# A change to a kernel

A Trainium2 kernel in raw Bass. Each change is traced through the code before it is run; then its result is given, and at the end why.

## The inputs

From the reference program:

~~~python
D_MODEL = 1024
BATCH = 1
SEQ = 256
DEPTH = 1
DEC_BATCH = 8
DEC_SEQ = 1
PAST_LEN = 2048
PAGE_SIZE = 128
CONV_CH = 384
CONV_WIDTH = 31
DIL_GROUPS = ((128, 1), (512, 4), (2048, 16))
DIL_HPG = 4
DIL_HEAD_DIM = 32
DIL_HEADS = 12
DIL_WIDTH = 384
MOBA_HEADS = 4
MOBA_HEAD_DIM = 64
MOBA_WIDTH = 256
MOBA_BLOCK = 256
MOBA_TOP_K = 3
MOBA_Q_CHUNK = 32
FF_HIDDEN = 4 * D_MODEL
N_BRANCH = 3
REL_BUCKETS = 32
REL_MAX_EXACT = 16
REL_MAX_DIST = 2048
N_ATT_HEADS = DIL_HEADS + MOBA_HEADS
NORM_EPS = 1e-6
IN_COLS = 2 * CONV_CH + 3 * DIL_WIDTH + 3 * MOBA_WIDTH + N_BRANCH * D_MODEL
kernel_name = 'gated_parallel_conv_dilated_moba_decoder_step'
F32 = jnp.float32
~~~

The reference program's inputs, by name, type and shape:

~~~text
x_prompt: float32 [1, 256, 1024]
x_sample: float32 [8, 1, 1024]
state_conv: float32 [1, 8, 30, 384]
state_dil_k0: float32 [1, 8, 128, 4, 32]
state_dil_v0: float32 [1, 8, 128, 4, 32]
state_dil_k1: float32 [1, 8, 512, 4, 32]
state_dil_v1: float32 [1, 8, 512, 4, 32]
state_dil_k2: float32 [1, 8, 2048, 4, 32]
state_dil_v2: float32 [1, 8, 2048, 4, 32]
cache_k: float32 [1, 160, 128, 4, 64]
cache_v: float32 [1, 160, 128, 4, 64]
page_table: int32 [8, 16]
rel_bias: float32 [32, 16]
norm_mix_g: float32 [1, 1024]
w_in: float32 [1, 1024, 5760]
b_gate: float32 [1, 3072]
conv_w: float32 [1, 31, 384]
conv_b: float32 [1, 384]
conv_ln_g: float32 [1, 384]
conv_ln_b: float32 [1, 384]
w_conv_out: float32 [1, 384, 1024]
dil_qn_g: float32 [1, 32]
dil_kn_g: float32 [1, 32]
w_dil_out: float32 [1, 128, 1024]
moba_qn_g: float32 [1, 64]
moba_kn_g: float32 [1, 64]
w_moba_out: float32 [1, 256, 1024]
w_out: float32 [1, 1024, 1024]
norm_ffn_g: float32 [1, 1024]
w_ff1: float32 [1, 1024, 4096]
w_ff2: float32 [1, 4096, 1024]
~~~

## The kernel

This version passes the check below. Parts that the changes do not touch are left out, as marked.

~~~python
from contextlib import ExitStack
import concourse.bass as bass
import numpy as np
from concourse import mybir
F32 = mybir.dt.float32
F32R = mybir.dt.float32r
I32 = mybir.dt.int32
U32 = mybir.dt.uint32
ALU = mybir.AluOpType
ACT = mybir.ActivationFunctionType
AX = mybir.AxisListType
P = 128
D = 1024
KD = D // P
SEQ, NS = 256, 8
T = SEQ + NS
C, KC, TAPS = 384, 3, 31
HALO = TAPS - 1
GROUPS = ((128, 1), (512, 4), (2048, 16))
NG, HPG, DH = 3, 4, 32
# ... lines 21 to 29 left out
TW = SEQ + P - 1
# ... lines 31 to 53 left out
POFF, _n = {}, 0
for _k, _w in (("g_mix", KD), ("g_ffn", KD), ("b_gate", 3 * KD), ("conv_w", KC * TAPS), ("conv_b", KC),
               ("ln_g", KC), ("ln_b", KC), ("dqn", 1), ("dkn", 1), ("mqn", 1), ("mkn", 1)):
    POFF[_k] = (_n, _n + _w)
    _n += _w
NPARAM = _n
# ... lines 60 to 64 left out
def shape_constants():
    c = np.zeros((P, NCONST), np.float32)
    p = np.arange(P)
    def put(name, a):
        lo, hi = OFF[name]
        c[:a.shape[0], lo:hi] = a.reshape(a.shape[0], hi - lo)
# ... lines 71 to 105 left out
def build_layer(nc, A, O):
    base = -(-nc.sbuf_base // 32) * 32
    room = nc.sbuf_usable_end - base
    scratch = nc.dram_tensor("bias_rows", [16, TW], F32).ap()
    with ExitStack() as ctx:
# ... lines 111 to 120 left out
        def sem(name):
            return ctx.enter_context(nc.semaphore(name))
        xT = sb("xT", [P, KD, T])
        const = sb("const", [P, NCONST])
        param = sb("param", [P, NPARAM])
        squ = sb("squ", [P, 2, T])
        rx = sb("rx", [P, T])
# ... lines 128 to 141 left out
        uext = sb("uext", [P, KC, HALO + SEQ])
        usx = sb("usx", [P, KC, NS, TAPS])
        ca = sb("ca", [P, KC, T])
        cb = sb("cb", [P, KC, T])
        csq = sb("csq", [P, KC, T], at=uext_at)
# ... lines 147 to 169 left out
        bias = sb("bias", [P, 92])
# ... lines 171 to 217 left out
        ps = ctx.enter_context(nc.psum_tensor("ps", [P, 8, 512], F32))
        def cst(name, rows=P):
            return const[0:rows, OFF[name][0]:OFF[name][1]]
        def par(name, k=0):
            return param[:, POFF[name][0] + k:POFF[name][0] + k + 1]
        ident, ones = cst("ident"), cst("ones")
        ps_s1 = ps[:, 4:6, :].rearrange("p a b -> p (a b)")
        first_in, const_in, page_in, hot_in, small_in, state_in = (sem(n) for n in (
            "first_in", "const_in", "page_in", "hot_in", "small_in", "state_in"))
        unit_in = [sem(f"unit_in{u}") for u in range(3)]
        x_in = [sem(f"x_in{t}") for t in range(3)]
        w_in = [sem(f"w_in{s}") for s in range(3)]
        wo_in = [sem(f"wo_in{s}") for s in range(2)]
        kv_in = [sem(f"kv_in{s}") for s in range(3)]
        e_in = [sem(f"e_in{s}") for s in range(2)]
        fw_in = [sem(f"fw_in{s}") for s in range(4)]
        rows_out, sv_in = sem("rows_out"), sem("sv_in")
        tab_clear, tab_in = sem("tab_clear"), sem("tab_in")
        stored, conv_stored, copied, y_stored = sem("stored"), sem("conv_stored"), sem("copied"), sem("y_stored")
        x_squared, x_std, x_scaled, h_turned, h_ready = (sem(n) for n in (
            "x_squared", "x_std", "x_scaled", "h_turned", "h_ready"))
        x_turned, x_out_dve, x_out_act = sem("x_turned"), sem("x_out_dve"), sem("x_out_act")
        rows_made, bias_made, bias_copied = sem("rows_made"), sem("bias_made"), sem("bias_copied")
        idx_ready = sem("idx_ready")
        whi_ready, wlo_ready, hin_hi, m_hi = sem("whi_ready"), sem("wlo_ready"), sem("hin_hi"), sem("m_hi")
        m_sum, inv_ready = sem("m_sum"), sem("inv_ready")
        z_done, z_evac = sem("z_done"), sem("z_evac")
        sq_ready, ms_done, std_done, qn_done = sem("sq_ready"), sem("ms_done"), sem("std_done"), sem("qn_done")
        rstd_done, expanded = sem("rstd_done"), sem("expanded")
# ... lines 247 to 253 stand in the diff
        route_ready, route_dot, sel_ready, sel_turned, selT_ready, sel_spread, sel_read = (sem(n) for n in (
            "route_ready", "route_dot", "sel_ready", "sel_turned", "selT_ready", "sel_spread", "sel_read"))
        mc_ready, mc_turned, dg_ready, max_spread, sub_ready, exp_done, sum_ready, den_dot, den_read = (
            sem(n) for n in ("mc_ready", "mc_turned", "dg_ready", "max_spread", "sub_ready", "exp_done",
                             "sum_ready", "den_dot", "den_read"))
        pvd_done, pvm_done, so_ready = sem("pvd_done"), sem("pvm_done"), sem("so_ready")
        vo_ready, vt_done, vd_copied = sem("vo_ready"), sem("vt_done"), sem("vd_copied")
        mean_done, xc_ready, csq_ready, var_done, cstd, cy_ready, cyn, csg, cact_ready = (sem(n) for n in (
            "mean_done", "xc_ready", "csq_ready", "var_done", "cstd", "cy_ready", "cyn", "csg", "cact_ready"))
        score_done, l_ready, p_exp, p_ready, pt_done, pt_evac, o_done, o_evac = (sem(n) for n in (
            "score_done", "l_ready", "p_exp", "p_ready", "pt_done", "pt_evac", "o_done", "o_evac"))
        gate_ready, br_done, br_read, m_ready = sem("gate_ready"), sem("br_done"), sem("br_read"), sem("m_ready")
        wo_done, x1_ready, x1_squared, x1_added, x1_summed, x1_std = (sem(n) for n in (
            "wo_done", "x1_ready", "x1_squared", "x1_added", "x1_summed", "x1_std"))
        h_hi, h_lo = sem("h_hi"), sem("h_lo")
        hi_ready, lo_ready, ff_done, bank_free = (sem(n) for n in (
            "hi_ready", "lo_ready", "ff_done", "bank_free"))
        ahi_ready, ra_ready, a_ready = sem("ahi_ready"), sem("ra_ready"), sem("a_ready")
        y_added, y_turned, y_evac = sem("y_added"), sem("y_turned"), sem("y_evac")
# ... lines 273 to 289 left out
        NAT = ([("q", U_MQ + t, 384 + P * t) for t in range(2)] + [("k", U_MK + t, 384 + P * t) for t in range(2)]
               + [("v", U_MV + t, 384 + P * t) for t in range(2)] + [("q", U_DQ + t, P * t) for t in range(3)]
               + [("v", U_DV + t, P * t) for t in range(3)] + [("k", U_DK + t, P * t) for t in range(3)]
               + [("s", t, 0) for t in range(3)] + [("u", t, P * t) for t in range(3)])
        N_V, N_U = 10, 16
        IT_SK, IT_V, ITEMS = NS, NS + 1, 2 * NS + 1
        SLOT = [0, 1, 2, 0, 1, 2, 0, 1] + [0] + [1, 0] * 4
        kv_parts = [1] * 8 + [3] + [1] * 8
        kv_arrived = [16 * sum(kv_parts[k] for k in range(s + 1) if SLOT[k] == SLOT[s]) for s in range(ITEMS)]
        SPREAD_BANK = [4, 4, 5, 5] * 2 + [6, 4, 5, 6, 4, 5, 6, 4]
        SPREAD_WAITS = [0] * 4 + [2, 2, 4, 4] + [0, 6, 8, 9, 10, 11, 12, 13]
        NAT_AT = {3.5: (0, 1), 10: (2, 3), 11: (4,), 12: (5,), 15: (6, 7), 17: (8,), 18: (9,), 19: (10, 11),
                  20: (12,), 21: (13, 14), 21.5: (15, 16), 22: (17,), 22.5: (18,), 23: (19,), 25: (20,)}
        SPREAD_AT = {4: (0, 1, 2, 3), 13: (4, 5), 17: (6, 7), 26: (8, 9, 10), 27: (11, 12, 13), 28: (14, 15)}
        SCORES_AT = {30.5: 0, 34: 1, 37.5: 2, 41: 3}
        EXP_AT = {32: 0, 35: 1, 39: 2, 42: 3}
        TURN_AT = {33.5: 0, 36.5: 1, 40.5: 2, 43.5: 3}
        VALUES_AT = {35: 0, 38.5: 1, 42.5: 2}
        NEW_AT, ROUTE_AT, TURN_SEL_AT, SPREAD_SEL_AT, TURN_MAX_AT, SPREAD_MAX_AT, EXPS_AT = 24, 26, 27, 28, 30, 31, 31
# ... lines 309 to 314 stand in the diff
        state = [(A[f"state_dil_k{g}"], A[f"state_dil_v{g}"], O[f"dk{g}_s"], O[f"dv{g}_s"]) for g in range(3)]
        def raw_unit(u, low=False):
            if u < NU:
                part = raw3(u // 3, rawlo if low else raw)
            else:
                part = out_part((u - NU) // 3, wo_lo if low else wo_raw)
            return part[:, :, u % 3 * P:(u % 3 + 1) * P]
        def weights1(slot, u):
            return fraw[slot][:, :].rearrange("p (k n) -> p k n", n=2 * P)[:, :, u * P:(u + 1) * P]
        def weights2(slot, u):
            return fraw[slot][:, u * D:(u + 1) * D].rearrange("p (k n) -> p k n", n=P)
        block = ctx.enter_context(nc.Block())
        def spread_bank(n):
            half = n % 2 * MW if n < NS else 0
            return ps[:, SPREAD_BANK[n], half:half + (MW if n < NS else 384)]
# ... lines 330 to 336 stand in the diff
            return (7, 6, 7)[q - BATCHES[BATCH[q]][0]]
        def reversed_tiles(ap):
            return ap.rearrange("p (t c) -> p t c", c=P)[:, :, ::-1]
        def load_bias(eng, h):
            src = bass.AP(scratch.tensor, h * TW, [[1, P], [HPG * TW, 4], [1, 256]])
            eng.dma_start(ebias[:, h % 2], src).then_inc(e_in[h % 2], 16)
        @block.sync
        def _(sp):
            xp = A["x_prompt"].rearrange("b (t p) d -> p (b t) d", p=P)
            sp.dma_start(xnat[0:NS, 2, :], A["x_sample"].rearrange("b t d -> (b t) d")).then_inc(x_in[2], 16)
            for t in range(2):
                sp.dma_start(xnat[:, t], xp[:, t]).then_inc(x_in[t], 16)
            def load(c):
                if c >= 3:
                    last = c - 3
                    if last < 15:
                        sp.wait_ge(z_done, 3 * last + 3)
                    if c == BR0:
                        sp.wait_ge(pvd_done, 1)
# ... lines 356 to 377 left out
            def copy_state(n):
                for g in (1, 2):
                    w = GROUPS[g][0]
                    for src, dst in ((state[g][0], state[g][2]), (state[g][1], state[g][3])):
                        a = src.rearrange("l n w h e -> (l n) (w h e)")[bass.ds(n, 1), P:w * P]
                        b = dst.rearrange("l n w h e -> (l n) (w h e)")[bass.ds(n, 1), 0:(w - 1) * P]
                        sp.dma_start(b, a).then_inc(copied, 16)
            for c in list(range(BR0)) + [BR1, BR0, WO0]:
# ... lines 386 to 391 left out
                if c == 10:
                    sp.wait_ge(nat_evac, N_V)
                    for g, (w, _) in enumerate(GROUPS):
                        t0 = 0 if w > P else 1
                        for src, o in ((knat, O[f"dk{g}_p"]), (vnat, O[f"dv{g}_p"])):
                            sp.dma_start(o.rearrange("l b (t p) h e -> p (l b t) (h e)", p=P),
                                         src[:, t0:2, g * P:(g + 1) * P]).then_inc(stored, 16)
# ... lines 399 to 401 left out
                    for src, o in ((knat, O["k_p"]), (vnat, O["v_p"])):
                        sp.dma_start(o.rearrange("l b (t p) h e -> p (l b t) (h e)", p=P),
                                     src[:, :, 384:640]).then_inc(stored, 16)
# ... lines 405 to 407 left out
                if c == 11:
                    sp.wait_ge(nat_evac, N_U)
# ... lines 410 to 417 left out
                if c == 14:
                    sp.wait_ge(z_done, 39)
                    for g, (w, dil) in enumerate(GROUPS):
                        src = state[g][1].rearrange("l n (i d) h e -> i d (l n) (h e)", d=dil)
                        sp.dma_start(stv[:, g], src[:, 0]).then_inc(sv_in, 16)
# ... lines 423 to 428 left out
            def load_ff(i, s, second):
                if second:
                    c = i * 4 + s
                    src = w2_v[:, (s % 2) * 16:(s % 2) * 16 + 16, bass.ds(i * 256 + (s // 2) * P, P)]
                    sp.dma_start(fraw[s][:, :].rearrange("p (k n) -> p k n", n=P), src).then_inc(fw_in[s], 16)
                else:
                    src = w1_v[:, :, bass.ds(i * 1024 + s * 256, 256)]
                    sp.dma_start(fraw[s][:, :].rearrange("p (k n) -> p k n", n=256), src).then_inc(fw_in[s], 16)
            sp.wait_ge(br_done, KD)
            for s in range(4):
# ... lines 439 to 441 left out
                if s == 2:
                    for src, dst in ((state[0][0], state[0][2]), (state[0][1], state[0][3])):
                        a = src.rearrange("l n w h e -> (l n) (w h e)")[:, P:P * P]
# ... lines 445 to 482 left out
        def _(pool):
# ... lines 484 to 495 left out
            pool.memset(uext[:, :, 0:HALO], 0.0).then_inc(padded, 1)
            pool.memset(smp[:, NS * ROWS * MH:], 0.0).then_inc(padded, 1)
            pool.memset(sdp[:, NG * 32:], 0.0).then_inc(padded, 1)
# ... lines 499 to 501 left out
            def load_kv(s):
# ... lines 503 to 511 left out
                if s == IT_SK:
                    for g, (w, dil) in enumerate(GROUPS):
                        src = state[g][0].rearrange("l n (i d) h e -> i d (l n) (h e)", d=dil)
                        pool.dma_start(stk[:, g], src[:, 0]).then_inc(kv_in[SLOT[s]], 16)
# ... lines 516 to 519 left out
                                            ).then_inc(kv_in[SLOT[s]], 16)
            def low(u):
                pool.wait_ge(whi_ready, u + 1)
                pool.tensor_tensor(raw_unit(u, True), raw_unit(u), whi[u % WR][:, :, :].bitcast(F32), ALU.subtract
                                   ).then_inc(wlo_ready, 1)
            def new_products():
                pool.wait_ge(z_evac, U_B)
                pool.wait_ge(qn_done, len(QK))
                pool.tensor_tensor(pnd[:, :, :], qkv[:, U_DQ:U_DQ + 3, SEQ:T], qkv[:, U_DK:U_DK + 3, SEQ:T], ALU.mult).then_inc(new_prod, 1)
                pool.tensor_tensor(pnm[:, :, :], qkv[:, U_MQ:U_MQ + 2, SEQ:T], qkv[:, U_MK:U_MK + 2, SEQ:T], ALU.mult).then_inc(new_prod, 1)
                pool.wait_ge(new_prod, 2)
                a = pnd[:, :, :].rearrange("p g n -> p (g n)").unsqueeze(2).broadcast_to([P, NG * NS, HPG])
                b = cst("hmask").unsqueeze(1).broadcast_to([P, NG * NS, HPG])
                pool.tensor_tensor(rnd[:, :, :], a, b, ALU.mult).then_inc(new_ready, 1)
                a = pnm[:, :, :].unsqueeze(3).broadcast_to([P, 2, NS, MH])
                b = cst("mmask").rearrange("p (t h) -> p t h", t=2).unsqueeze(2).broadcast_to([P, 2, NS, MH])
                pool.tensor_tensor(rnm[:, :, :, :], a, b, ALU.mult).then_inc(new_ready, 1)
            def gate_sample():
                pool.wait_ge(z_evac, U_G)
# ... lines 539 to 546 stand in the diff
                    load_kv(KV_AT[u])
                if u == U_G + 3:
                    new_products()
                if u == U_G + 2:
                    gate_sample()
                    gate_prompt(0)
                if u == U_G + 3:
                    gate_prompt(1)
                    gate_prompt(2)
        @block.tensor
        def _(pe):
            def warm():
                pe.wait_ge(first_in, 16)
                for _ in range(WARM):
                    pe.matmul(ps[:, KD - 1, 0:P], ident, ident, start=True, stop=True)
            def turn_x():
                pe.wait_ge(x_in[2], 16)
                for i in range(KD):
                    ins = pe.transpose(ps[:, 4, i * NS:(i + 1) * NS], xnat[0:NS, 2, i * P:(i + 1) * P], ident[0:NS, 0:NS])
                ins.then_inc(x_turned, 1)
                for t in range(2):
                    pe.wait_ge(x_in[t], 16)
                    for i in range(KD):
                        at = i % 2 * SEQ + t * P
# ... lines 571 to 637 left out
            def natural(i):
# ... lines 639 to 644 left out
                elif i > 3:
                    pe.wait_ge(nat_evac, sum(x[0] != "q" for x in NAT[:i - 1]))
# ... lines 647 to 653 left out
                if kind in "qkv":
                    ins = pe.transpose(ps[0:NS, bank, 256:384], qkv[:, u, SEQ:T], ident)
# ... lines 656 to 660 left out
                else:
                    pe.wait_ge(u_ready, u + 2)
                    pe.transpose(ps[0:HALO, bank, 0:P], uext[:, u, SEQ:SEQ + HALO], ident)
                    ins = pe.transpose(ps[0:NS, bank, 256:384], usx[:, u, :, HALO], ident)
                ins.then_inc(nat_done, 1)
            def spread_query(n):
# ... lines 667 to 672 left out
                lo, hi = (384, 640) if n < NS else (0, 384)
                sel = pickq[:, n % NS:n % NS + 1].broadcast_to([2 * DH, P])
                pe.matmul(spread_bank(n), sel, q2[:, lo:hi], start=True, stop=True).then_inc(qb_done, 1)
# ... lines 676 to 723 left out
            def sums(i):
                if i == 0:
                    pe.wait_ge(exp_done, 3)
                    pe.wait_ge(padded, 3)
# ... lines 728 to 742 left out
            def conv_mean():
                pe.wait_ge(conv_done, 1)
                for t in range(KC):
                    ins = pe.matmul(ps[:, 2, 0:T], ones, ca[:, t], start=t == 0, stop=t == KC - 1)
                ins.then_inc(mean_done, 1)
            def conv_var():
                pe.wait_ge(csq_ready, 1)
                for t in range(KC):
                    ins = pe.matmul(ps[:, 2, 0:T], ones, csq[:, t], start=t == 0, stop=t == KC - 1)
                ins.then_inc(var_done, 1)
            def scores(h):
                if h == 0:
                    pe.wait_ge(prod_done, 2 * NS)
                    pe.wait_ge(nat_evac, N_U)
                else:
                    pe.wait_ge(pt_evac, 3 * h)
                r = slice(h * DH, (h + 1) * DH)
                for g in range(NG):
                    pe.matmul(ps[:, 6, g * P:(g + 1) * P], qkv[r, U_DQ + g, 0:P], qkv[r, U_DK + g, 0:P],
                              start=True, stop=True)
                for g in range(NG):
                    pe.matmul(ps[:, 4 + g // 2, g % 2 * SEQ:g % 2 * SEQ + SEQ], qkv[r, U_DQ + g, P:SEQ], qkv[r, U_DK + g, 0:SEQ],
                              start=True, stop=True)
                r = slice(h % 2 * ME, (h % 2 + 1) * ME)
                pe.matmul(ps[:, 6, 384:512], qkv[r, U_MQ + h // 2, 0:P], qkv[r, U_MK + h // 2, 0:P], start=True, stop=True)
                pe.matmul(ps[:, 5, SEQ:512], qkv[r, U_MQ + h // 2, P:SEQ], qkv[r, U_MK + h // 2, 0:SEQ],
                          start=True, stop=True).then_inc(score_done, 1)
            def turn_probs(h):
                pe.wait_ge(p_ready, 4 * (h + 1))
                for b in range(12):
                    ins = pe.transpose(ps[:, 4 + b // 4, (b % 4) * P:(b % 4 + 1) * P], logits[:, b * P:(b + 1) * P], ident)
                    if b % 4 == 3:
                        ins.then_inc(pt_done, 1)
            def values_prompt(h):
                pe.wait_ge(pt_evac, 3 * (h + 1))
# ... lines 778 to 784 stand in the diff
                    return ins
                out = ps[h * DH:(h + 1) * DH, 3, :]
                v = [[vnat[:, t, g * P + h * DH:g * P + (h + 1) * DH] for t in range(2)] for g in range(NG)]
                run(out[:, 0:P], [(v[g][0], g) for g in range(NG)])
                run(out[:, P:256], [(v[g][t], 3 + 2 * g + t) for g in range(NG) for t in range(2)])
                out = ps[h % 2 * ME:(h % 2 + 1) * ME, 3, :]
                v = [vnat[:, t, 384 + h * ME:384 + (h + 1) * ME] for t in range(2)]
                run(out[:, 256:384], [(v[0], 9)])
                run(out[:, 384:512], [(v[t], 10 + t) for t in range(2)]).then_inc(o_done, 1)
            def branches(i):
                if i == 0:
                    pe.wait_ge(so_ready, 2)
                    pe.wait_ge(o_evac, 8)
                    pe.wait_ge(z_evac, NU)
                    pe.wait_ge(w_in[BR1 % 3], arrived[BR1])
                if i >= 2:
                    pe.wait_ge(br_read, i - 1)
                b0 = 3 * (i % 2)
                cols = slice(i * P, (i + 1) * P)
                pe.matmul(ps[:, b0, 0:T], rawb(BR1)[:, 0, cols], oT[:, 0], start=True, stop=True)
# ... lines 805 to 809 left out
                for t in range(KC):
                    ins = pe.matmul(ps[:, b0 + 2, 0:T], rawb(BR0)[:, t, cols], ca[:, t], start=t == 0, stop=t == KC - 1)
# ... lines 812 to 816 left out
            def sum_x1():
                pe.wait_ge(x1_added, KD - 2)
                pe.matmul(ps[:, 0, 0:T], ones, rx[:, :], start=True, stop=False)
                pe.wait_ge(x1_squared, KD)
                pe.matmul(ps[:, 0, 0:T], ones, squ[:, (KD - 1) % 2], start=False, stop=True).then_inc(x1_summed, 1)
# ... lines 822 to 825 left out
            def extras(at):
                for q in EXPAND_AT.get(at, ()):
# ... lines 828 to 830 left out
                for i in NAT_AT.get(at, ()):
                    natural(i)
                for n in SPREAD_AT.get(at, ()):
# ... lines 834 to 915 left out
        def _(sc):
            sc.dma_start(const[:, 0:NFIRST], A["const"][:, 0:NFIRST]).then_inc(first_in, 16)
            sc.dma_start(param[:, :], A["param"]).then_inc(small_in, 16)
            sc.wait_ge(first_in, 16)
            sc.activation(ssx[:, 6:7], cst("eps"), ACT.Sqrt)
            for k, t in enumerate((2, 0, 1)):
# ... lines 922 to 925 left out
                sc.activation(ssx[0:n, 3 + t:4 + t], ssx[0:n, t:t + 1], ACT.Sqrt, bias=cst("eps", n), scale=1.0 / D
                              ).then_inc(x_std, 1)
            sc.wait_ge(small_in, 16)
            def tables_out():
# ... lines 930 to 932 left out
                sc.copy(bias[:, :], ps[:, 3, 0:92]).then_inc(bias_copied, 2)
            def x_out(b):
                sc.wait_ge(x_turned, b + 2)
                sc.copy(xT[:, 2 * b:2 * b + 2, 0:SEQ], ps[:, b, :].rearrange("p (a c) -> p a c", a=2)
# ... lines 937 to 953 left out
            for i in range(KD):
                sc.wait_ge(h_turned, i + 1)
                sc.activation(acts[0][:, i], ps[:, H_BANK[i], 0:T], ACT.Copy, scale=par("g_mix", i)).then_inc(hin_hi, 1)
# ... lines 957 to 960 left out
            def take(j):
# ... lines 962 to 967 left out
                if j in Q_UNITS:
                    zr = reversed_tiles(z[:, 0:SEQ])
                    sc.activation(square(q)[:, 0:SEQ].rearrange("p (t c) -> p t c", c=P), zr, ACT.Square)
                    sc.activation(square(q)[:, SEQ:T], z[:, SEQ:T], ACT.Square).then_inc(sq_ready, 1)
                    sc.copy(qkv[:, j, 0:SEQ].rearrange("p (t c) -> p t c", c=P), zr)
                    sc.copy(qkv[:, j, SEQ:T], z[:, SEQ:T]).then_inc(z_evac, 1)
# ... lines 974 to 984 left out
                elif j < U_G:
                    sc.copy(ca[:, j - U_A], z).then_inc(z_evac, 1)
                else:
                    sc.activation(gate_tile(j - U_G), z, ACT.Identity, bias=par("b_gate", j - U_G)).then_inc(z_evac, 1)
            def deviation(b):
# ... lines 990 to 993 left out
                sc.activation(stdc[0:r, b % 2], ps[0:r, 6, 0:T], ACT.Sqrt, bias=cst("eps", r)).then_inc(std_done, 1)
            def natural_out(i):
# ... lines 996 to 1010 left out
                if kind == "s":
                    sc.copy(usx[:, u, :, 0:HALO], ps[:, bank, 0:240].rearrange("p (n t) -> p n t", n=NS)
                            ).then_inc(nat_evac, 1)
                else:
                    off = {"k": 0, "v": 640, "u": 1280}[kind] + col
                    sc.copy(snat[:, off:off + P], ps[0:NS, bank, 256:384]).then_inc(nat_evac, 1)
# ... lines 1017 to 1023 left out
                if SUMS[i] == "d":
                    sc.wait_ge(pvd_done, 1)
                else:
                    sc.wait_ge(pvm_done, n)
                if i:
                    sc.wait_ge(vt_done, i)
                if i and SUMS[i - 1] == "d":
                    sc.copy(vd_t[:, :], ps[:, 7, 64:96]).then_inc(vd_copied, 1)
                sc.copy(vo[:, :], ps[:, 7, 256:512]).then_inc(vo_ready, 1)
            def conv_square():
                sc.wait_ge(xc_ready, KC)
                sc.activation(csq[:, :, :], cb[:, :, :], ACT.Square).then_inc(csq_ready, 1)
            def conv_deviation():
                sc.wait_ge(var_done, 1)
                sc.activation(rx[:, :], ps[:, 2, 0:T], ACT.Sqrt, bias=cst("eps"), scale=1.0 / C).then_inc(cstd, 1)
            def conv_affine():
                sc.wait_ge(cy_ready, 1)
                for t in range(KC):
                    sc.activation(ca[:, t], cb[:, t], ACT.Identity, bias=par("ln_b", t), scale=par("ln_g", t)
# ... lines 1043 to 1048 stand in the diff
                    sc.activation(logits[:, lo:hi], logits[:, lo:hi], ACT.Exp, bias=nmax[:, k:k + 1],
                                  accum_out=psum_[:, k:k + 1]).then_inc(p_exp, 1)
            def prompt_scale(h):
                sc.wait_ge(inv_ready, h + 1)
                for k, (lo, hi) in enumerate(((0, 384), (384, 1152), (1152, 1280), (1280, 1536))):
                    sc.activation(logits[:, lo:hi], logits[:, lo:hi], ACT.Copy, scale=pinv[:, k:k + 1]
                                  ).then_inc(p_ready, 1)
            def probs_out(h):
                if h == 0:
                    sc.wait_ge(conv_stored, 16 * 3)
                for b in range(3):
                    sc.wait_ge(pt_done, 3 * h + b + 1)
                    if h >= 1 and b == 0:
                        sc.wait_ge(o_done, h)
                    sc.copy(probT[:, b * 512:(b + 1) * 512], ps[:, 4 + b, :]).then_inc(pt_evac, 1)
            def outputs_out(h):
                sc.wait_ge(o_done, h + 1)
                r = slice(h * DH, (h + 1) * DH)
                sc.copy(oT[r, 0, 0:SEQ].rearrange("p (t c) -> p t c", c=P), reversed_tiles(ps[r, 3, 0:256])).then_inc(o_evac, 1)
                r = slice(h % 2 * ME, (h % 2 + 1) * ME)
                sc.copy(oT[r, 1 + h // 2, 0:SEQ].rearrange("p (t c) -> p t c", c=P), reversed_tiles(ps[r, 3, 256:512])).then_inc(o_evac, 1)
            for j in range(NU):
                take(j)
                if j in MEAN_AT:
                    deviation(MEAN_AT[j])
                if j + WR < NU:
                    high(j + WR)
                if j + 0.5 in MEAN_AT:
                    deviation(MEAN_AT[j + 0.5])
                for at in (j, j + 0.5):
                    for i in NAT_AT.get(at, ()):
                        natural_out(i)
                    if at == 6:
                        tables_out()
                    if at in EXP_AT:
                        prompt_exp(EXP_AT[at])
                        prompt_scale(EXP_AT[at])
                    if at in TURN_AT:
                        probs_out(TURN_AT[at])
                    if at in VALUES_AT:
# ... lines 1089 to 1094 stand in the diff
                        conv_square()
                    if at == VAR_CONV_AT:
                        conv_deviation()
            conv_affine()
            outputs_out(3)
            def high_merged(i):
                sc.wait_ge(m_sum, i + 1)
                sc.copy(acts[0][:, i], mtmp[:, i % 2, 0]).then_inc(m_hi, 1)
            gv = gates[:, :, :].rearrange("p (b i) t -> p b i t", b=3)
            for i in range(KD):
                sc.activation(gv[:, :, i], gv[:, :, i], ACT.Sigmoid).then_inc(gate_ready, 1)
                if 1 <= i <= WR:
                    high(NU + i - 1)
                if i >= 2:
                    high_merged(i - 2)
            high_merged(KD - 2)
            high_merged(KD - 1)
            def high_ff1(i, u):
                s, n = (u // 2) % 4, u // 8
# ... lines 1114 to 1122 left out
            for i in range(KD):
                sc.wait_ge(x1_ready, i + 1)
                sc.activation(hs[0][:, i], xT[:, i], ACT.Copy, scale=par("g_ffn", i)).then_inc(h_hi, 1)
                if i == 0:
                    sc.activation(rx[:, :], xT[:, 0], ACT.Square).then_inc(x1_squared, 1)
                else:
                    if i >= 3:
                        sc.wait_ge(x1_added, i - 2)
                    sc.activation(squ[:, i % 2], xT[:, i], ACT.Square).then_inc(x1_squared, 1)
# ... lines 1132 to 1137 left out
            sc.activation(rx[:, :], ps[:, 0, 0:T], ACT.Sqrt, bias=cst("eps"), scale=1.0 / D).then_inc(x1_std, 1)
# ... lines 1139 to 1172 left out
        def _(v):
# ... lines 1174 to 1179 left out
            v.tensor_copy(xT[:, :, SEQ:T], ps[:, 4, 0:KD * NS].rearrange("p (i n) -> p i n", n=NS)).then_inc(x_out_dve, 1)
            v.wait_ge(page_in, 16)
            v.wait_ge(first_in, 16)
            v.tensor_scalar(pidx[:, :], ptab[:, :], float(PAGE // ROWS), cst("sub8"), ALU.mult, ALU.add
# ... lines 1184 to 1189 left out
            for b in (2, 3):
                v.wait_ge(x_turned, b + 2)
                v.tensor_copy(xT[:, 2 * b:2 * b + 2, 0:SEQ], ps[:, b, :].rearrange("p (a c) -> p a c", a=2)
                              ).then_inc(x_out_dve, 1)
            v.wait_ge(small_in, 16)
            for i in range(KD):
                v.wait_ge(h_turned, i + 1)
                v.wait_ge(hin_hi, i + 1)
                v.scalar_tensor_tensor(acts[1][:, i], ps[:, H_BANK[i], 0:T], par("g_mix", i), acts[0][:, i].bitcast(F32),
# ... lines 1199 to 1204 left out
            def norm_heads(q):
                u = QK[q]
                g = par("mqn" if q < 2 else "mkn" if q < 4 else "dqn" if q < 7 else "dkn")
# ... lines 1208 to 1215 left out
                                q2[0:NS, col:col + P].bitcast(F32), ALU.subtract).then_inc(q_split, 1)
            def score_cache(n):
                k = kv[SLOT[n]][:, :].rearrange("p (r c) -> p r c", c=MW)
                v.wait_ge(kv_in[SLOT[n]], kv_arrived[n])
                v.wait_ge(qb_done, n // 2 * 2 + 2)
                q = spread_bank(n).unsqueeze(1).broadcast_to([P, ROWS, MW])
                v.tensor_tensor(k, k, q, ALU.mult).then_inc(prod_done, 1)
            def sum_heads(n):
                v.wait_ge(prod_done, n + 1)
                v.tensor_reduce(sm[:, n], kv[SLOT[n]][:, :].rearrange("p (a e) -> p a e", e=ME), AX.X, ALU.add
                                ).then_inc(kred_done, 1)
            def score_state(lo, hi):
                v.wait_ge(kv_in[SLOT[IT_SK]], kv_arrived[IT_SK])
                for n in range(lo, hi):
                    v.wait_ge(qb_done, NS + n + 1)
                    v.tensor_tensor(stk[:, :, n], stk[:, :, n],
                                    spread_bank(NS + n).rearrange("p (g c) -> p g c", g=NG), ALU.mult
                                    ).then_inc(prod_done, 1)
                if hi == NS:
# ... lines 1235 to 1244 stand in the diff
                            v.wait_ge(padded, 1)
                            v.wait_ge(nat_evac, N_U)
                            v.tensor_scalar(acc, src, w[:, c, 0:1], par("conv_b", c), ALU.mult, ALU.add
                                            ).then_inc(conv_step[c], 1)
                        else:
                            v.wait_ge(conv_step[c], k)
                            v.scalar_tensor_tensor(ca[:, c, 0:SEQ] if k == TAPS - 1 else acc, src, w[:, c, k:k + 1], acc,
                                                   ALU.mult, ALU.add).then_inc(conv_step[c], 1)
            def sample_taps():
                v.wait_ge(nat_evac, N_U)
                v.wait_ge(u_ready, 1)
                w = param[:, POFF["conv_w"][0]:POFF["conv_w"][1]].rearrange("p (c k) -> p c k", c=KC)
                for c in range(KC):
                    step(v.tensor_tensor(usx[:, c], usx[:, c], w[:, c:c + 1, :].broadcast_to([P, NS, TAPS]), ALU.mult))
                step(v.tensor_reduce(ca[:, :, SEQ:T], usx[:, :, :, :], AX.X, ALU.add))
                b = param[:, POFF["conv_b"][0]:POFF["conv_b"][1]].unsqueeze(2).broadcast_to([P, KC, NS])
                for c in range(KC):
                    v.wait_ge(conv_step[c], TAPS)
                v.tensor_tensor(ca[:, :, SEQ:T], ca[:, :, SEQ:T], b, ALU.add).then_inc(conv_done, 1)
            def nh(ap):
                return ap.rearrange("p (n h) -> p n h", h=4)
            def rows_n(lo, width):
                return bias[:, lo:lo + width].unsqueeze(1).broadcast_to([P, NS, width])
            def new_rows():
                v.wait_ge(new_dot, 1)
                v.wait_ge(bias_copied, 2)
                for g in range(4):
                    cols = slice(g * 32, g * 32 + 32)
                    v.scalar_tensor_tensor(nh(ln[:, cols]), nh(ps[:, 7, cols]), s_d if g < NG else s_m,
                                           rows_n(76 + 4 * g, 4), ALU.mult, ALU.add).then_inc(new_read, 1)
            def route_sums():
                v.wait_ge(kred_done, NS)
                v.tensor_reduce(rt[:, :].rearrange("p (n h) -> p n h", h=MH),
                                sm[:, :, :].rearrange("p n (r h) -> p n h r", h=MH), AX.X, ALU.add).then_inc(route_ready, 1)
                v.wait_ge(route_ready, 1)
                step(v.scalar_tensor_tensor(sm[:, :, :], sm[:, :, :], s_m, rows_n(0, 64), ALU.mult, ALU.add))
            def state_logits():
                v.wait_ge(kred_done, NS + 1)
                for g in range(NG):
                    cols = slice(g * 32, g * 32 + 32)
                    ins = v.scalar_tensor_tensor(nh(sd[:, cols]), nh(sd[:, cols]), s_d, rows_n(64 + 4 * g, 4),
                                                 ALU.mult, ALU.add)
# ... lines 1287 to 1290 left out
            def select_blocks():
# ... lines 1292 to 1298 left out
                for k in range(1, TOPK):
                    step(v.scalar_tensor_tensor(selb[:, :], io, topf[:, k:k + 1], selb[:, :], ALU.is_equal, ALU.add))
                v.tensor_scalar(selb[:, :], selb[:, :], -NEG, NEG, ALU.mult, ALU.add).then_inc(sel_ready, 1)
# ... lines 1302 to 1304 left out
            def cache_maxima():
# ... lines 1306 to 1308 left out
                v.tensor_tensor(m4, m4, mask, ALU.add).then_inc(sel_read, 1)
# ... lines 1310 to 1329 left out
            def sample_sums():
                v.wait_ge(exp_done, 3)
                v.tensor_reduce(ssum[:, 0:32], sd.rearrange("p (g m) -> p m g", g=NG), AX.X, ALU.add
                                ).then_inc(sum_ready, 1)
                v.tensor_reduce(nh(ssum[:, 32:64]), sm[:, :, :].rearrange("p n (r h) -> p n h r", h=MH), AX.X, ALU.add
                                ).then_inc(sum_ready, 1)
                step(v.tensor_reduce(lmax[:, :], ln[:, 0:96].rearrange("p (g m) -> p m g", g=NG), AX.X, ALU.add))
            def sample_denominators():
                v.wait_ge(den_dot, 1)
                v.tensor_tensor(gmx[:, 0:32], ps[:, 2, 0:32], lmax[:, :], ALU.add)
                v.tensor_tensor(gmx[:, 32:64], ps[:, 2, 32:64], ln[:, 96:128], ALU.add).then_inc(den_read, 1)
                v.wait_ge(den_read, 1)
                step(v.reciprocal(rden[:, :], gmx[:, :]))
            def outputs_dilated():
                v.wait_ge(vd_copied, 1)
                vd = qkv[:, U_DV:U_DV + 3, SEQ:T].unsqueeze(3).broadcast_to([P, NG, NS, HPG])
                t1v = t1[:, :, :].rearrange("p g (n h) -> p g n h", h=HPG)
                step(v.tensor_tensor(t1v, ln[:, 0:96].rearrange("p (g n h) -> p g n h", g=NG, h=HPG), vd, ALU.mult))
                step(v.tensor_reduce(lmax[:, :], t1[:, :, :].rearrange("p g m -> p m g"), AX.X, ALU.add))
                step(v.tensor_tensor(lmax[:, :], lmax[:, :], vd_t[:, :], ALU.add))
# ... lines 1350 to 1352 left out
                v.tensor_reduce(oT[:, 0, SEQ:T], nh(lmax[:, :]), AX.X, ALU.add).then_inc(so_ready, 1)
            def outputs_moba():
                v.wait_ge(vt_done, NS + 1)
                vm = qkv[:, U_MV:U_MV + 2, SEQ:T].unsqueeze(3).broadcast_to([P, 2, NS, MH])
# ... lines 1357 to 1359 left out
                step(v.tensor_tensor(t2[:, :, :], t2[:, :, :], ps[:, 7, 0:64].rearrange("p (t m) -> p t m", t=2), ALU.add))
# ... lines 1361 to 1363 left out
                v.tensor_reduce(oT[:, 1:3, SEQ:T], t2v, AX.X, ALU.add).then_inc(so_ready, 1)
            def conv_center():
                v.wait_ge(mean_done, 1)
                for t in range(KC):
                    v.scalar_tensor_tensor(cb[:, t], ps[:, 2, 0:T], -1.0 / C, ca[:, t], ALU.mult, ALU.add
                                           ).then_inc(xc_ready, 1)
            def conv_scale():
                v.wait_ge(cstd, 1)
                step(v.reciprocal(rx[:, :], rx[:, :]))
                v.tensor_tensor(cb[:, :, :], cb[:, :, :], rx[:, :].unsqueeze(1).broadcast_to([P, KC, T]), ALU.mult
                                ).then_inc(cy_ready, 1)
            def conv_swish():
                v.wait_ge(csg, 1)
                v.tensor_tensor(ca[:, :, :], ca[:, :, :], csq[:, :, :], ALU.mult).then_inc(cact_ready, 1)
            def prompt_logits(h):
# ... lines 1379 to 1385 left out
                v.scalar_tensor_tensor(logits[:, 0:384].rearrange("p (g c) -> p g c", g=NG),
                                       ps[:, 6, 0:384].rearrange("p (g c) -> p g c", g=NG), s_d, e[:, 0:3, P:256],
                                       ALU.mult, ALU.add)
                v.scalar_tensor_tensor(logits[:, 384:1152].rearrange("p (g c) -> p g c", g=NG),
                                       ps_s1[:, 0:768].rearrange("p (g c) -> p g c", g=NG), s_d, e[:, 0:3, :],
                                       ALU.mult, ALU.add)
                v.scalar_tensor_tensor(logits[:, 1152:1280], ps[:, 6, 384:512], s_m, e[:, 3, P:256], ALU.mult, ALU.add)
                step(v.scalar_tensor_tensor(logits[:, 1280:1536], ps[:, 5, SEQ:512], s_m, e[:, 3, :], ALU.mult, ALU.add))
                for k, (lo, hi) in enumerate(((0, 384), (384, 1152), (1152, 1280), (1280, 1536))):
                    ins = v.tensor_reduce(nmax[:, k:k + 1], logits[:, lo:hi], AX.X, ALU.max, negate=True)
# ... lines 1396 to 1416 left out
            norm_heads(4)
            norm_heads(5)
            score_cache(3)
            norm_heads(6)
            sum_heads(3)
            query_low(6)
            query_low(7)
            invert(3)
            score_cache(4)
            query_low(8)
            sum_heads(4)
            norm_heads(7)
            norm_heads(8)
            score_cache(5)
            norm_heads(9)
            sum_heads(5)
            score_cache(6)
            sum_heads(6)
            score_cache(7)
# ... lines 1436 to 1468 stand in the diff
            prompt_probs(3)
            conv_scale()
            sample_denominators()
            outputs_dilated()
            conv_swish()
            outputs_moba()
            def merge(i):
                v.wait_ge(br_done, i + 1)
                v.wait_ge(gate_ready, i + 1)
                if i >= 2:
                    v.wait_ge(m_ready, i - 1)
                b0 = 3 * (i % 2)
                g = gates[:, :, :].rearrange("p (b i) t -> p b i t", b=3)[:, :, i]
                mt = mtmp[:, i % 2]
                v.tensor_tensor(mt, ps[:, b0:b0 + 3, 0:T], g, ALU.mult).then_inc(br_read, 1)
                v.wait_ge(br_read, i + 1)
                step(v.tensor_tensor(mt[:, 0], mt[:, 0], mt[:, 1], ALU.add))
                v.tensor_tensor(mt[:, 0], mt[:, 0], mt[:, 2], ALU.add).then_inc(m_sum, 1)
            def low_merged(i):
# ... lines 1488 to 1495 left out
            def low_x1(k):
                v.wait_ge(h_hi, k + 1)
                v.scalar_tensor_tensor(hs[1][:, k], xT[:, k], par("g_ffn", k), hs[0][:, k].bitcast(F32),
# ... lines 1499 to 1504 left out
            for i in range(KD):
                v.wait_ge(wo_done, i + 1)
                v.tensor_tensor(xT[:, i], xT[:, i], ps[:, 6 + i % 2, 0:T], ALU.add).then_inc(x1_ready, 1)
                if i:
                    low_x1(i - 1)
                if i >= 2:
# ... lines 1511 to 1513 left out
                    v.tensor_tensor(rx[:, :], rx[:, :], squ[:, (i - 1) % 2], ALU.add).then_inc(x1_added, 1)
# ... lines 1515 to 1522 left out
            step(v.reciprocal(rinv[:, :], rx[:, :]))
# ... lines 1524 to 1542 left out
            def add_residual(i, m):
                v.wait_ge(ff_done, i * 8 + 4 * m + 40)
                v.tensor_tensor(yT[:, m:m + 1], xT[:, bass.ds(i * 2 + m, 1)], ps[:, 4 + m:5 + m, 0:T], ALU.add
# ... lines 1546 to 1559 left out
_OUTS = [("y_prompt", (1, SEQ, D)), ("y_sample", (NS, 1, D)), ("conv_p", (1, 1, HALO, C)), ("conv_s", (1, NS, HALO, C))] \
    + [(f"d{x}{g}_p", (1, 1, min(GROUPS[g][0], SEQ), HPG, DH)) for g in range(NG) for x in "kv"] \
    + [(f"d{x}{g}_s", (1, NS, GROUPS[g][0], HPG, DH)) for g in range(NG) for x in "kv"] \
    + [("k_p", (1, 1, SEQ, MH, ME)), ("v_p", (1, 1, SEQ, MH, ME)), ("k_s", (1, NS, 1, MH, ME)), ("v_s", (1, NS, 1, MH, ME))]
def kernel(**inputs):
# ... lines 1565 to 1570 left out
    a["param"] = np.concatenate(
        [cols(inputs["norm_mix_g"], KD), cols(inputs["norm_ffn_g"], KD), cols(inputs["b_gate"], 3 * KD),
         np.asarray(inputs["conv_w"])[0].reshape(TAPS, KC, P).transpose(2, 1, 0).reshape(P, KC * TAPS),
         cols(inputs["conv_b"], KC), cols(inputs["conv_ln_g"], KC), cols(inputs["conv_ln_b"], KC)]
# ... lines 1575 to 1586 left out
    return tuple(r.results[0][f"out_{n}"] for n, _ in _OUTS)
~~~

## The check

Each version is built for the chip and then run in the instruction-level simulator with its race detector on. The run must end, and the outputs must be finite and agree with the reference within bounds. A version can fail by a data race, a semaphore race, a deadlock, NaN or inf, wrong values, a read of memory that it has not written, or a refusal by the build. The simulator fills memory that was never written with NaN and refuses most reads of bytes that still belong to an earlier tile.

## Change 1, to the kernel above

~~~diff
--- before.py
+++ after.py
@@ -247,7 +247,7 @@
         q2_clear, q2_hi, q_split, pick_ready = sem("q2_clear"), sem("q2_hi"), sem("q_split"), sem("pick_ready")
         nat_done, nat_evac = sem("nat_done"), sem("nat_evac")
         qb_done, prod_done, kred_done = sem("qb_done"), sem("prod_done"), sem("kred_done")
-        padded, u_ready, conv_done = sem("padded"), sem("u_ready"), sem("conv_done")
+        padded, u_ready, conv_done, tap_ready = sem("padded"), sem("u_ready"), sem("conv_done"), sem("tap_ready")
         conv_step = [sem(f"conv_step{c}") for c in range(KC)]
         dve = sem("dve_step")
         new_prod, new_ready, new_dot, new_read = sem("new_prod"), sem("new_ready"), sem("new_dot"), sem("new_read")
@@ -309,6 +309,8 @@
         SUMS = ["m0", "m1", "m2", "m3", "m4", "m5", "d", "m6", "m7"]
         SUMS_AT = {32: 0, 33.5: 1, 35.5: 2, 37: 3, 39: 4, 40.5: 5, 42: 6, 43: 7, 44: 8}
         MEAN_CONV_AT, VAR_CONV_AT, DEN_AT = 41, 42.5, 43.5
+        TAP_AT = {23 + k / 2: k for k in range(TAPS)}
+        ADD_AT = {25 + k: tuple(x for x in (2 * k, 2 * k + 1) if 0 < x < TAPS) for k in range((TAPS + 1) // 2)}
         KV_AT = {2: 0, 3: 1, 5: 2, 10: 3, 13: 4, 16: 5, 18: 6, 21: 7, 25: 8, 28: 9, 31: 10, 33: 11, 35: 12, 37: 13, 39: 14,
                  41: 15, 42: 16}
         s_d, s_m = DH ** -0.5, ME ** -0.5
@@ -330,7 +332,9 @@
         def gate_tile(i):
             return gates[:, (i + 2 * KD) % (3 * KD)]
         def taps_at(c):
-            return ps[:, 3, 0:SEQ] if c == 2 else ps[:, 2, c * SEQ:(c + 1) * SEQ]
+            return ps[:, 2, c * SEQ:(c + 1) * SEQ]
+        def tap_buffer(k):
+            return rx[:, 0:SEQ] if k % 3 == 2 else squ[:, k % 3, 0:SEQ]
         def square(q):
             return rx[:, :] if q % 3 == 2 else squ[:, q % 3]
         def expand_bank(q):
@@ -539,8 +543,14 @@
                 pool.tensor_tensor(usx[:, :, :, HALO], ca[:, :, SEQ:T], cb[:, :, SEQ:T], ALU.mult).then_inc(u_ready, 1)
             def gate_prompt(c):
                 pool.tensor_tensor(uext[:, c, HALO:], ca[:, c, 0:SEQ], cb[:, c, 0:SEQ], ALU.mult).then_inc(u_ready, 1)
+            def add_tap(k):
+                pool.wait_ge(tap_ready, k)
+                pool.wait_ge(conv_step[2], k)
+                pool.tensor_tensor(ca[:, 2, 0:SEQ], ca[:, 2, 0:SEQ], tap_buffer(k), ALU.add).then_inc(conv_step[2], 1)
             for u in range(NU + KD):
                 low(u)
+                for k in ADD_AT.get(u, ()):
+                    add_tap(k)
                 if u == 0:
                     pool.dma_start(hot[:, :], A["hot"]).then_inc(hot_in, 16)
                 if u in KV_AT:
@@ -778,7 +788,7 @@
                 if h >= 1:
                     pe.wait_ge(o_evac, 2 * h)
                 else:
-                    pe.wait_ge(conv_step[2], TAPS)
+                    pe.wait_ge(nat_evac, N_U)
                 def run(out, steps):
                     for k, (lhsT, b) in enumerate(steps):
                         ins = pe.matmul(out, lhsT, probT[:, b * P:(b + 1) * P], start=k == 0, stop=k == len(steps) - 1)
@@ -1043,6 +1053,17 @@
                                   ).then_inc(cyn, 1)
                 sc.wait_ge(cyn, KC)
                 sc.activation(csq[:, :, :], ca[:, :, :], ACT.Sigmoid).then_inc(csg, 1)
+            def tap(k):
+                w = param[:, POFF["conv_w"][0] + 2 * TAPS + k:POFF["conv_w"][0] + 2 * TAPS + k + 1]
+                src = uext[:, 2, k:k + SEQ]
+                if k == 0:
+                    sc.wait_ge(u_ready, KC + 1)
+                    sc.wait_ge(padded, 1)
+                    sc.activation(ca[:, 2, 0:SEQ], src, ACT.Identity, bias=par("conv_b", 2), scale=w).then_inc(conv_step[2], 1)
+                    return
+                if k >= 4:
+                    sc.wait_ge(conv_step[2], k - 2)
+                sc.activation(tap_buffer(k), src, ACT.Copy, scale=w).then_inc(tap_ready, 1)
             def prompt_exp(h):
                 sc.wait_ge(l_ready, h + 1)
                 for k, (lo, hi) in enumerate(((0, 384), (384, 1152), (1152, 1280), (1280, 1536))):
@@ -1089,6 +1110,8 @@
                         outputs_out(VALUES_AT[at])
                     if at == EXPS_AT:
                         exps()
+                    if at in TAP_AT:
+                        tap(TAP_AT[at])
                     if at in SUMS_AT:
                         sums_out(SUMS_AT[at])
                     if at == MEAN_CONV_AT:
@@ -1235,10 +1258,10 @@
                     v.wait_ge(prod_done, 2 * NS)
                     v.tensor_reduce(sd, stk[:, :, :, :].rearrange("p g n (h e) -> p (g n h) e", e=DH), AX.X, ALU.add
                                     ).then_inc(kred_done, 1)
-            def taps(cs, lo, hi):
+            def taps(lo, hi):
                 w = param[:, POFF["conv_w"][0]:POFF["conv_w"][1]].rearrange("p (c k) -> p c k", c=KC)
                 for k in range(lo, hi):
-                    for c in cs:
+                    for c in range(2):
                         src, acc = uext[:, c, k:k + SEQ], taps_at(c)
                         if k == 0:
                             v.wait_ge(u_ready, KC + 1)
@@ -1436,33 +1459,33 @@
             sum_heads(7)
             new_rows()
             route_sums()
-            taps((2,), 0, 3)
+            taps(0, 2)
             select_blocks()
-            taps((2,), 3, 6)
+            taps(2, 3)
             score_state(0, 3)
             selection_row()
             score_state(3, NS)
             cache_maxima()
             state_logits()
-            taps((2,), 6, 9)
+            taps(3, 5)
             spread_maxima()
-            taps((2,), 9, 12)
+            taps(5, 6)
             subtract_maxima()
-            taps((2,), 12, 15)
+            taps(6, 8)
             prompt_logits(0)
-            taps((2,), 15, 23)
+            taps(8, 12)
             prompt_probs(0)
             sample_sums()
-            taps((2,), 23, TAPS)
-            taps((0, 1), 0, 8)
+            taps(12, 14)
+            taps(14, 17)
             prompt_logits(1)
-            taps((0, 1), 8, 12)
+            taps(17, 20)
             prompt_probs(1)
-            taps((0, 1), 12, 20)
+            taps(20, 24)
             prompt_logits(2)
-            taps((0, 1), 20, 24)
+            taps(24, 27)
             prompt_probs(2)
-            taps((0, 1), 24, TAPS)
+            taps(27, TAPS)
             sample_taps()
             prompt_logits(3)
             conv_center()
~~~

### Trace

1. Hunks in order.
- A new semaphore `tap_ready` is added.
- `TAP_AT` puts tap k at scalar position 23 + k/2. `ADD_AT` puts adds on Pool: unit 25 gets (1), 26 gets (2, 3), and so on up to 40, which gets (30).
- `taps_at(c)` now covers bank 2 only. `tap_buffer(k)` is squ[0], squ[1] or rx by k%3.
- Pool gains `add_tap` after `low(u)`.
- PE `values_prompt(0)` swaps `conv_step[2]` >= 31 for `nat_evac` >= 16.
- Scalar gains `tap(k)`.
- Vector `taps` now runs c = 0, 1 only, from just after `route_sums`.

2. Tap coverage on Vector. The ranges are 0-2, 2-3, 3-5, 5-6, 6-8, 8-12, 12-14, 14-17, 17-20, 20-24, 24-27 and 27-31. They are contiguous, and each k runs both channels. The k = 0 branch sets acc in `ps[:, 2, c*256:...]`, and k = 30 writes `ca[:, c, 0:SEQ]`. Every step waits `conv_step[c], k`, so the same-engine read-after-write is held by a semaphore.

3. Counting channel 2. Tap 0 increments `conv_step[2]` to 1. `add_tap(1)` waits `tap_ready` >= 1 and `conv_step[2]` >= 1, and raises it to 2. `add_tap(15)` waits 15 and 15, and leaves 16. `add_tap(30)` leaves 31 = TAPS. `sample_taps` waits `conv_step[c], TAPS`, so it is met exactly. Tap k makes `tap_ready` equal k, since tap 0 returns before that increment.

4. Could two engines' increments of `conv_step[2]` meet a wait ambiguously? Scalar increments it once. Pool's first increment follows a wait for that value, and each later one follows a wait for the previous. The order is total, so there is no semaphore race.

5. Buffer reuse. Tap 4 writes squ[1], last used by tap 1. It waits `conv_step[2], 2`, reached only by add 1. Tap 3 writes squ[0] with no wait, but tap 0 never used a buffer. Tap 5 (rx) waits 3, after add 2. Tap 6 (squ[0]) waits 4, after add 3. Tap 30 waits 28, after add 27. The write-after-read chain is complete.

6. Who holds squ and rx before 23.5? `square(q)` writes them on Scalar, and PE reads them for the mean squares. The `deviation` body's wait is left out, but its output activation reads the PE result in bank 6 that consumes these squares. The normalised dilated k units are transposed at `NAT_AT` 21 and 21.5, and Scalar evacuates those items before 23, so every mean square precedes tap 1. Afterwards `conv_deviation` writes rx at 42.5 behind `var_done`, which follows `conv_done`, which follows 31 on `conv_step[2]`. Overlays declared on squ or rx in the left-out lines are not visible.

7. Is `ca[:, 2, 0:SEQ]` free at tap 0? It holds the projection that `gate_prompt(2)` reads. Tap 0 waits `u_ready, KC + 1` = 4, and the fourth increment is `gate_prompt(2)`'s own. The same wait covers `uext[:, 2, HALO:]`. The halo comes from the first `padded` memset, covered by `padded, 1`. The columns SEQ:T are untouched by taps. `csq` lies over uext, but `conv_square` runs on Scalar after `xc_ready`, which depends on `conv_done`; every tap read was consumed by an add before that.

8. Does tap 0 at 23 deadlock with `gate_prompt(2)` at Pool unit 24? `natural_out(19)` already sits at Scalar 23, ahead of the tap, and its transpose waits `u_ready` >= 3, which is `gate_prompt(1)` at unit 24. The new wait asks for one more instruction, directly behind it. `low(24)` needs `high(24)`, issued by Scalar no later than j = 23 for any WR >= 1. No cycle.

9. Later waits of Scalar on Pool. Tap 5 at 25.5 needs add 2 at unit 26, and tap 7 at 26.5 needs add 4 at unit 27. `low(27)` needs `high(27)`, issued by j = 26. Pool may also be held by `load_kv`, whose waits are left out; slot reuse suggests the following.
- Load 8 at 25 needs the sums of item 6, and load 9 at 28 those of item 7. The printed `score_cache` and `sum_heads` waits for those items name no late Scalar work.
- Load 10 at 31 needs `kred_done` 9. Tap 17 at 31.5 needs add 14 at unit 32. `exps()` at 31 is earlier on Scalar and consumes `subtract_maxima`, which Vector issues after the state reduction.
- Load 11 at 33 needs the first value sum. Tap 21 at 33.5 needs add 18 at 34, but `sums_out(0)` at 32 already waited on `pvm_done`.
- Load 12 at 35 and tap 25 at 35.5: `sums_out(1)` at 33.5 covers the second sum. Load 13 at 37 and tap 29 at 37.5: `sums_out(2)` at 35.5 covers the third.
At units 31, 33, 35 and 37 the adds precede `load_kv`, so taps on whole positions need less still. No cycle is found.

10. End of the chain: Vector `sample_taps` needs add 30 at Pool unit 40. Load 14 at 39 reuses the slot of item 12, whose sum m3 is at PE 37. PE waits for `conv_done` only in `conv_mean` at 41. Pool therefore reaches 40 without `sample_taps`.

11. `values_prompt(0)` and bank 3. The old wait protected channel 2's accumulator there. That accumulator now lives in SBUF `ca`, so the removed wait has no subject. The naturals' scalar reads are covered by `nat_evac, N_U`: of 21 items 5 are "q", leaving 16. Later heads keep `o_evac`.

12. Bank 2 is occupied earlier. Vector now writes it from `route_sums` on, formerly only after `sample_sums`. The k = 0 wait on `nat_evac, N_U` is kept, so naturals are clear. Printed users of bank 2 are `conv_mean`, `conv_var` and the denominators. `conv_mean` waits `conv_done` and `conv_var` follows through `csq_ready`. The denominators' `DEN_AT` is 43.5. Does a selection or maximum product (`route_dot`, `sel_spread`, `max_spread`) use bank 2 meanwhile? Those outputs are in left-out lines. As the Trainium skill's PSUM page states, two engines on one bank and quadrant collide, so this is the exposed place, but no printed line puts such a product there.

13. Operand rules. The activation with [P,1] scale and bias is a form `conv_affine` already uses, and Copy with a pointer scale appears in `prompt_scale`. Pool adds fp32 SBUF tiles only, so it stays off PSUM. Pool's consecutive in-place adds wait on their own semaphore. Weight column 2*TAPS + k matches `w[:, 2, k]`; the bias is `par("conv_b", 2)`, added once. Rounding changes only slightly.

14. Weighing. The counts, buffer rotation and handshakes close. The riskiest new access is tap k overwriting `tap_buffer(k)`, closed by `sc.wait_ge(conv_step[2], k - 2)`. Residual doubt lies in early bank 2 use and hidden overlays. The forecast is a pass.

Verdict before the run: it passes the check (chance of passing: 77 in 100).

### Result

The version passed the check. It also gave the right result on a Trainium2 chip.

## Why change 1 passed

A near version deadlocked:

~~~text
DeadlockException: Deadlock detected!
simulate(): machine quiescent with 44 timeline(s) still parked — deadlock:
  core 0 I-2104: parked on SemWait { wait: SyncWait { sync_type: semaphore, id: 175, ant_name: Some("conv_step2"), wait_mode: sem_ge_imm, wait_value: Some(31), wait_reg: None }, receive_overhead_ns: 29 }
  core 0 I-221: parked on SemWait { wait: SyncWait { sync_type: semaphore, id: 152, ant_name: Some("z_done"), wait_mode: sem_ge_imm, wait_value: Some(39), wait_reg: None }, receive_overhead_ns: 0 }
[cut]
~~~

From that version to this one:

~~~diff
--- before.py
+++ after.py
@@ -789,5 +789,5 @@
                     pe.wait_ge(o_evac, 2 * h)
                 else:
-                    pe.wait_ge(conv_step[2], TAPS)
+                    pe.wait_ge(nat_evac, N_U)
                 def run(out, steps):
                     for k, (lhsT, b) in enumerate(steps):
~~~

The easiest place to break is PE's `values_prompt(0)`, run at position 35. In the passing version it waits `pe.wait_ge(nat_evac, N_U)`. That is 16, reached once Scalar has evacuated the last natural, placed at 25.

The near version kept `pe.wait_ge(conv_step[2], TAPS)`, that is 31. At position 35 Scalar issues `outputs_out(0)` before `tap(24)`. It starts with `sc.wait_ge(o_done, h + 1)`, and `o_done` comes from `values_prompt(0)`. Taps 24 to 30 sit behind it, so `conv_step[2]` can reach at most 24: tap 0 plus adds 1 to 23. PE waits for Scalar, and Scalar for PE.

The message shows `conv_step2` >= 31 parked. I-2104 is likely PE's instruction, though `sample_taps` on Vector has the same wait. I-221's `z_done` >= 39 matches `sp.wait_ge(z_done, 39)`, starved because PE stopped.

Before the change Vector made all channel 2 steps and finished them without `outputs_out(0)`, so the old wait could be met. It guarded the accumulator in bank 3. The accumulator is now `ca[:, 2, 0:SEQ]`, and `sample_taps` still waits for 31, so dropping PE's wait loses no data order. The rule comes from the code and the message: an in-order queue must not wait for a count whose producers sit behind an instruction needing work that this queue issues only after that wait.

The trace in hindsight. The forecast was right. Step 11 decided it only in part: it shows that "the removed wait has no subject". No step shows that keeping the wait would close a cycle through `outputs_out(0)`, which precedes `tap(24)`. Step 9 follows Scalar's waits on Pool but leaves this edge out.

Step 6 is false: "transposed at `NAT_AT` 21 and 21.5". The dilated k items are 12, 13 and 14, placed at 20 and 21; 21.5 holds two "s" items. Its conclusion stands.

Step 12 is also false where it says "Printed users of bank 2 are `conv_mean`, `conv_var` and the denominators". The printed copy of `ps[:, b, :]` into `xT` with b = 2 reads bank 2 before the taps, and `branches` writes `ps[:, b0 + 2, 0:T]` there, read by `merge`, after them. Neither overlaps the taps in time, so its conclusion is not changed.

Steps 6, 9 and 12 rested partly on left-out lines: the `deviation` wait, the `load_kv` waits and the users of bank 2. The simulator pass settles these doubts for the check, and the chip gave the right result.

To carry over. When part of a counted chain moves to another engine's queue, take every wait on its final count and check whether the remaining producers sit behind an instruction that needs work the waiting engine issues only after that wait.
